# Hybrid block: state-space scan, latent attention, gated merge, expert-choice mixture

A Trainium2 kernel in Tile, and a series of changes to it. Each change is traced through the code, then its result is given.

The kernel normalises and modulates the tokens, projects them block by block through `win`, runs a chunked state-space scan in four groups, adds latent attention, and ends with an expert-choice mixture. TensorE accumulates in PSUM tiles of the tags `pa`, `pg` and `pw`; `mm3` sums three products of high and low float32r parts, made by ScalarE together with VectorE or, for `wqs` and `wos`, GpSimd. `win_load`, `win_prep` and `f_u`, `f_kv`, `f_q` or `f_gate` form a pipeline over four `raw` slots and two `ws` slots. The first half lies inside `tc.manual_schedule()`, which keeps the written order on each engine; afterwards Tile schedules. Data dependencies and slot reuse are ordered by semaphores that Tile derives from the order of the code.

## The inputs

The reference program's inputs, by name, type and shape:

~~~text
x: float32 [1, 512, 1024]
c: float32 [1, 1024]
ctx: float32 [1, 256, 1024]
c_ctx: float32 [1024]
w_ada: float32 [1, 1024, 6144]
b_ada: float32 [1, 6144]
norm1_g: float32 [1, 1024]
norm2_g: float32 [1, 1024]
w_in: float32 [1, 1024, 3232]
q_a_g: float32 [1, 384]
w_qb: float32 [1, 384, 768]
kv_a_g: float32 [1, 256]
w_kvb: float32 [1, 256, 1024]
q_norm_g: float32 [1, 96]
k_norm_g: float32 [1, 96]
w_mla_o: float32 [1, 512, 1024]
ssm_lam_re: float32 [1, 2, 32, 64]
ssm_lam_im: float32 [1, 2, 32, 64]
ssm_log_dt: float32 [1, 2, 32]
ssm_b_re: float32 [1, 2, 32, 64, 16]
ssm_b_im: float32 [1, 2, 32, 64, 16]
ssm_c_re: float32 [1, 2, 32, 16, 64]
ssm_c_im: float32 [1, 2, 32, 16, 64]
ssm_d: float32 [1, 512]
w_glu: float32 [1, 512, 512]
b_glu: float32 [1, 512]
w_ssm_o: float32 [1, 512, 1024]
w_out: float32 [1, 1024, 1024]
w_router: float32 [1, 1024, 16]
w_e_gate: float32 [1, 16, 1024, 2816]
w_e_up: float32 [1, 16, 1024, 2816]
w_e_down: float32 [1, 16, 2816, 1024]
~~~

## The kernel

This version passes the check below. Parts that the changes do not touch are left out, as marked.

~~~python
import math
from contextlib import ExitStack
import concourse.bass as bass
import concourse.tile as tile
from concourse import mybir
from concourse._compat import with_exitstack
F32 = mybir.dt.float32
F32R = mybir.dt.float32r
I32 = mybir.dt.int32
U32 = mybir.dt.uint32
AF = mybir.ActivationFunctionType
ALU = mybir.AluOpType
AX = mybir.AxisListType
PSUM = bass.MemoryType.PSUM
DRAM = bass.MemoryType.DRAM
D = 1024
SEQ = 512
CTX = 256
L = 8
NCX = CTX // L
NXX = SEQ // L
NCH = NCX + NXX
NH = 8
NE = 16
CAP = 64
FF = 2816
EPS = 1e-6
# ... lines 28 to 30 left out
TWO_PI = 2.0 * math.pi
# ... lines 32 to 34 left out
RMAGIC = 12582912.0
GELU_C = math.sqrt(2.0 / math.pi)
PK = {}
_off = 0
for _n, _w in (("c", 8), ("cc", 8), ("bada", 48), ("g1n", 8), ("g2n", 8), ("qag", 3), ("kvag", 2),
               ("bglu", 4), ("sd", 4), ("lre", 32), ("lim", 32), ("ldt", 32), ("gq", 1), ("gk", 1),
               ("grope", 128), ("rcos", 128), ("rsin", 128), ("ident", 128), ("hmask", 16),
               ("stack", 32), ("tok", 4)):
    PK[_n] = (_off, _w)
    _off += _w
NPK = _off
NTRI = 193
NR, NL = 12, 7
RING = "rrrrlll" + "rrl" * 4
MARK = None
@with_exitstack
def hybrid_block(ctx: ExitStack, tc: tile.TileContext, A, out, dbg=None, stop=99):
    nc = tc.nc
    V, S, G, T = nc.vector, nc.scalar, nc.gpsimd, nc.tensor
    dma, dmr = nc.sync.dma_start, G.dma_start
    def pool(name, st=ctx, **kw):
        return st.enter_context(tc.tile_pool(name=name, bufs=kw.pop("bufs", 1), reuse_waits="tile", **kw))
    const = ctx.enter_context(tc.tile_pool(name="const", bufs=1))
    psw = ctx.enter_context(tc.tile_pool(name="psw", bufs=2, space=PSUM))
    psa = ctx.enter_context(tc.tile_pool(name="psa", bufs=2, space=PSUM))
    psg = ctx.enter_context(tc.tile_pool(name="psg", bufs=2, space=PSUM))
    dram = ctx.enter_context(tc.tile_pool(name="dram", bufs=1, space=DRAM))
    cur = {}
    def cst(name, shape, dt=F32, p="const"):
        return (const if p == "const" else cur[p]).tile(shape, dt, name=name, tag=name)
    def tl(p, name, shape, dt=F32):
        return cur[p].tile(shape, dt, name=name, tag=p)
    def sm(name, shape, dt=F32):
        return cur["sml"].tile(shape, dt, name=name, tag="sm")
    def pa(name, shape=(128, 512)):
        return psa.tile(list(shape), F32, name=name, tag="pa")
    def pg(name, shape=(128, 512)):
        return psg.tile(list(shape), F32, name=name, tag="pg")
    def pw(name, shape=(128, 2, 512)):
        return psw.tile(list(shape), F32, name=name, tag="pw")
    def dt_(name, shape, dt=F32):
        return dram.tile(shape, dt, name=name, tag=name)
    def tt(o, a, b, op, e=None):
        (e or V).tensor_tensor(o, a, b, op=op)
    def mul(o, a, b, e=None):
        tt(o, a, b, ALU.mult, e)
    def add(o, a, b, e=None):
        tt(o, a, b, ALU.add, e)
    def sub(o, a, b, e=None):
        tt(o, a, b, ALU.subtract, e)
    def ts(o, a, s1, s2=None, o0=ALU.mult, o1=ALU.add, e=None):
        if s2 is None:
            (e or V).tensor_scalar(o, a, s1, None, op0=o0)
        else:
            (e or V).tensor_scalar(o, a, s1, s2, op0=o0, op1=o1)
    def stt(o, a, s, b, o0, o1, e=None):
        (e or V).scalar_tensor_tensor(o, a, s, b, op0=o0, op1=o1)
    def split(src, hi, lo, scale=1.0, e=None):
        S.activation(hi, src, AF.Copy, scale=scale)
        if scale == 1.0:
            sub(lo, src, hi.bitcast(F32), e)
        else:
            stt(lo, src, scale, hi.bitcast(F32), ALU.mult, ALU.subtract, e)
    def mm3(o, a, b, first, last):
        T.matmul(o, a[0], b[0], start=first, stop=False)
        T.matmul(o, a[0], b[1], start=False, stop=False)
        T.matmul(o, a[1], b[0], start=False, stop=last)
    def rsqrt_g(o, v, shape):
        h = sm("rs_h", shape, I32)
        V.tensor_scalar(h, v.bitcast(I32), 1, None, op0=ALU.logical_shift_right)
        yield
        y = sm("rs_y", shape, I32)
        ts(y, h, -1.0, 1597463007.0)
        y = y.bitcast(F32)
        yield
        t = sm("rs_t", shape)
        for i in range(3):
            mul(t, y, y)
            yield
            stt(t, t, -0.5, v, ALU.mult, ALU.mult)
            yield
            stt(o if i == 2 else y, t, 1.5, y, ALU.add, ALU.mult)
            yield
    def rsqrt(o, v, shape):
        for _ in rsqrt_g(o, v, shape):
            pass
    MARK and MARK("const")
    pk = cst("pk", [128, NPK])
    dma(pk, A["pk"])
    def P(n):
        o, w = PK[n]
        return pk[:, o:o + w]
    ident = P("ident")
    ones = cst("ones", [128, 1])
    V.memset(ones, 1.0)
    acol = cst("acol", [128, 3, 4, 4, 2])
# ... lines 131 to 133 left out
    us = dt_("us", [4, 128, 8, 128])
    gs = dt_("gs", [16, 128, 512])
    kd = dt_("kd", [4, 128, 240])
    ys = dt_("ys", [128, 4, 512])
# ... lines 138 to 144 left out
    ph1 = ctx.enter_context(ExitStack())
    ph1s = ctx.enter_context(ExitStack())
    for n, k in (("dt", 5), ("bt", 1), ("qq", 1), ("zz", 1), ("early", 1), ("ptmp", 2), ("bd", 1), ("kc", 1),
                 ("rt", 1), ("rr", 2), ("xc", 1), ("pt", 2), ("m4", 2), ("uu", 1), ("yb", 1)):
        cur[n] = pool(n, ph1s, bufs=k, side="right")
    cur["hxp"] = pool("hxp", ph1, bufs=5)
    def ada_part(p, k, w):
        for q in range(4):
            T.matmul(p[32 * q:32 * q + 32, :], scv[:, k].rearrange("p s n -> p (s n)"), w[q], start=(k == 0), stop=(k == 7))
    def ada_end(t, p, r):
        S.copy(r, p)
        pc = pg(f"adac{t}", (128, 4, 8))
        for b in range(4):
            T.matmul(pc[:, b, :], r[:, 128 * b:128 * b + 128], ident[:, 0:128:16], start=True, stop=True)
        bc = P("bada")[:, 16 * t:16 * t + 16].rearrange("p (q b) -> p q b", q=4)
        add(acol[:, t], pc.rearrange("p b (q s) -> p q b s", s=2), bc[:, :, :, None].to_broadcast([128, 4, 4, 2]))
        rows[t] = r
    def wada_src(t, kn, kh, q):
        return wada[:, kn * kh:kn * kh + kn, (4 * t + q) * 512:(4 * t + q + 1) * 512]
    MARK and MARK("prologue")
    pha = ph1.enter_context(ExitStack())
    for n, k in (("xx", 4), ("jk", 1)):
        cur[n] = pool(n, pha, bufs=k)
    man = ph1.enter_context(ExitStack())
    man.enter_context(tc.manual_schedule())
    xv = A["x"].rearrange("(c l) d -> c l d", l=L)
    cv = A["ctx"].rearrange("(c l) d -> c l d", l=L)
    X = []
    for j in range(4):
        t = tl("xx", f"X{j}", [NCH, 2, D])
        dma(t[0:NCX], cv[:, 2 * j:2 * j + 2, :])
        dma(t[NCX:NCH], xv[:, 2 * j:2 * j + 2, :])
        X.append(t)
    craw = cst("craw", [128, 2, 32, 16], p="early")
# ... lines 179 to 183 left out
    def wada_load(kh, tags):
        q = 0
        while q < 4:
            n, big = tags.pop(0)
            t = tl(n, f"wada{kh}{q}", [128, 2, 2, 512] if big else [128, 1, 2, 512])
            for i in range(1 + big):
                wt[kh, q] = t[:, i]
                dma(t[:, i], wada_src(0, 2, kh, q))
                q += 1
    wada_load(0, [("hxp", 1), ("hxp", 1)])
    wada_load(1, [("hxp", 1), ("hxp", 1)])
    wada_load(2, [("m4", 0), ("m4", 0), ("rr", 0), ("rr", 0)])
    S.activation(sc2v[:, 0], P("c"), AF.Silu)
    S.activation(sc2v[:, 1], P("cc"), AF.Silu)
    for s in range(2):
        V.tensor_copy(scv[:, :, s, :], sc2v[:, s, :, None].to_broadcast([128, 8, 16]))
    lre, lim = P("lre"), P("lim")
    W32 = [128, 32]
    def rr(*gs):
        gs = list(gs)
        while gs:
            for g in list(gs):
                if next(g, rr) is rr:
                    gs.remove(g)
    def late_by(n, g):
        for _ in range(n):
            yield
        yield from g
    def c32(name):
        return cst(name, W32, p="early")
    def expm1_parts(a, ex, em1):
        k = sm("ek", W32)
        ts(k, a, LOG2E, RMAGIC)
        yield
# ... lines 218 to 234 left out
        for n in range(8, 0, -1):
            stt(t, t, 1.0 / math.factorial(n), f, ALU.add, ALU.mult)
            yield
        mul(t, t, s)
        yield
        add(ex, t, s)
        if em1 is not None:
            stt(em1, s, -1.0, t, ALU.add, ALU.add)
        yield
    MARK and MARK("s5par")
    ssx = cst("ssx", [NCH, L])
    rstd = cst("rstd1", [NCH, L])
    for l in range(L):
        jk = tl("jk", "sqj", [NCH, D])
        S.activation(jk, X[l // 2][:, l % 2, :], AF.Square, accum_out=ssx[:, l:l + 1])
    dtv, za, zb = c32("dtv"), c32("za"), c32("zb")
    ex, em1 = c32("ex"), c32("em1")
    sh, ch, br, ab = c32("sh"), c32("ch"), c32("br"), c32("ab")
    sb, cb = c32("sb"), c32("cb")
# ... lines 254 to 277 left out
    def xnorm(hf):
        l0 = 4 * hf
        vx = sm("vx", [NCH, 4])
        ts(vx, ssx[:, l0:l0 + 4], 1.0 / D, EPS)
        yield
        yield from rsqrt_g(rstd[:, l0:l0 + 4], vx, [NCH, 4])
        for l in range(l0, l0 + 4):
            ts(X[l // 2][:, l % 2, :], X[l // 2][:, l % 2, :], rstd[:, l:l + 1])
            yield
    xt = []
    def xt_half(hf):
        if not hf:
            xt.extend([tl("pt", "xTa", [128, 4, 512]), tl("bt", "xTb", [128, 4, 512])])
        for kp in range(4):
            p = pw("xT")
            pv = p[:, :, 0:4 * NCH].rearrange("p k (l c) -> p k l c", l=4)
            k = 2 * kp
            for kk in range(2):
                for l in range(4):
                    lx = 4 * hf + l
                    T.transpose(pv[:, kk, l, :], X[lx // 2][:, lx % 2, 128 * (k + kk):128 * (k + kk) + 128],
                                ident[0:NCH, 0:NCH])
            S.copy(xt[k // 4][:, k % 4:k % 4 + 2, 256 * hf:256 * hf + 256].rearrange("p k (l c) -> p k l c", l=4),
                   pv[:, :, :, NCX:])
            V.tensor_copy(hc[:, k:k + 2, 128 * hf:128 * hf + 128].rearrange("p k (l c) -> p k l c", l=4),
                          pv[:, :, :, :NCX])
            for _ in range(4):
                yield
    def cmul(o, a, b, shape, mk=None, e=None):
        mk = mk or sm
        u, w = mk("cm_u", shape), mk("cm_w", shape)
        sh2 = [shape[0], 2] + shape[2:]
        mul(u, a, b[:, 0:1].to_broadcast(sh2), e)
        mul(w, a[:, ::-1], b[:, 1:2].to_broadcast(sh2), e)
        sub(o[:, 0], u[:, 0], w[:, 0], e)
        add(o[:, 1], u[:, 1], w[:, 1], e)
    def dtl(name, shape):
        return tl("dt", name, shape)
    def bcm(x, n):
        return x.to_broadcast([128, 2, n, 32])
# ... lines 318 to 350 left out
    def powers2():
# ... lines 352 to 364 left out
        yield
    def rot():
        u, w = sm("nu", W32), sm("nw", W32)
        mul(u, cb, cb)
        mul(w, sb, sb)
        yield
        add(u, u, w)
        yield
        ts(u, u, -0.5, 1.5)
        yield
        mul(e8[:, 0, 0], cb, u)
        mul(e8[:, 0, 1], sb, u)
        yield
        for j in range(9):
            i, o = max(0, j - 3), max(0, j - 2)
            u, w = sm("nu", W32), sm("nw", W32)
            mul(u, e8[:, i, 1], e8[:, i, 1])
            mul(w, e8[:, i, 0], e8[:, i, 1])
            yield
            mul(e8[:, o, 0], e8[:, i, 0], e8[:, i, 0])
            yield
            sub(e8[:, o, 0], e8[:, o, 0], u)
            ts(e8[:, o, 1], w, 2.0, None)
            yield
    def bbar_g():
        inv, t1, t2 = sm("inv", W32), sm("t1", W32), sm("t2", W32)
        mul(t1, lre, lre)
        mul(t2, lim, lim)
        yield
        add(t1, t1, t2)
        yield
        V.reciprocal(inv, t1)
        yield
        mul(t1, nre, lre)
        mul(t2, nim, lim)
        yield
        add(t1, t1, t2)
        yield
        mul(qri[:, 0], t1, inv)
        yield
        mul(t1, nim, lre)
        mul(t2, nre, lim)
        yield
        sub(t1, t1, t2)
        yield
        mul(qri[:, 1], t1, inv)
        yield
        for h in range(2):
            hs_ = slice(16 * h, 16 * h + 16)
            cmul(bbar[:, :, hs_], braw[:, :, hs_], qri[:, :, hs_, None].to_broadcast([128, 2, 16, 16]), [128, 2, 16, 16], dtl)
            yield
    rr(expm1_parts(P("ldt"), dtv, None))
    mul(za, lre, dtv)
    rr(expm1_parts(za, ex, em1), trig(), late_by(5, xnorm(0)))
    S.activation(sh, br, AF.Sin)
    S.activation(ch, ab, AF.Sin)
    rr(xnorm(1), late_by(2, powers2()), late_by(2, powers()), late_by(8, xt_half(0)))
    wada_load(3, [("zz", 0), ("xc", 0), ("xx", 1)])
    pada = pg("ada0")
    for k in range(2):
        ada_part(pada, k, [wt[0, q][:, k] for q in range(4)])
    rr(xt_half(1), rot(), late_by(8, bbar_g()))
    for k in range(2, 8):
        ada_part(pada, k, [wt[k // 2, q][:, k % 2] for q in range(4)])
    PTs, RTs, MTs, BTs, Qs = {}, {}, {}, {}, {}
    SH = [128, 8, 8, 16]
    def lpb(t, ri, gb):
        return t[:, ri, 8 * gb:8 * gb + 8, :, None].to_broadcast(SH)
    def hb(z, ri, gb):
        return z[:, ri, 8 * gb:8 * gb + 8, None, :].to_broadcast(SH)
    def half(z, d):
        return z[:, 4 * d:4 * d + 4]
    def s5_P(gb):
        PT = tl("pt", "PT", [128, 2, 8, 8, 16])
        mul(PT[:, 0], hb(craw, 0, gb), lpb(lt_, 0, gb), G)
        for d in range(2):
            u = tl("ptmp", "pu", [128, 4, 8, 16])
            mul(u, half(hb(craw, 1, gb), d), half(lpb(lt_, 1, gb), d), G)
            add(half(PT[:, 0], d), half(PT[:, 0], d), u, G)
        mul(PT[:, 1], hb(craw, 0, gb), lpb(lt_, 1, gb), G)
        for d in range(2):
            u = tl("ptmp", "pu", [128, 4, 8, 16])
            mul(u, half(hb(craw, 1, gb), d), half(lpb(lt_, 0, gb), d), G)
            sub(half(PT[:, 1], d), half(PT[:, 1], d), u, G)
        PTs[gb] = PT
    def s5_Q(gb):
        Q = tl("qq", "Q", [128, 2, 8, 8, 16])
        for ri in range(2):
            mul(Q[:, ri], hb(bbar, 0, gb), lpb(lq, ri, gb))
            for d in range(2):
                u = tl("dt", "qu", [128, 4, 8, 16])
                mul(u, half(hb(bbar, 1, gb), d), half(lpb(lq, 1 - ri, gb), d))
                tt(half(Q[:, ri], d), half(Q[:, ri], d), u, ALU.add if ri else ALU.subtract)
        Qs[gb] = Q
    def s5_B(gb):
        Q = Qs[gb]
        BT = tl("bt", "BT", [128, 2, 8, 128])
        for dr in range(2):
            for ri in range(2):
                p = pa("pbt", (128, 4, 128))
                for q in range(4):
                    T.transpose(p[:, q, :], Q[:, ri, 4 * dr + q].rearrange("p m h -> p (m h)"), ident)
                S.copy(BT[:, ri, 4 * dr:4 * dr + 4, :], p)
        BTs[gb] = BT
    def s5_bd(gb):
        cs = slice(8 * gb, 8 * gb + 8)
        S.copy(bd[0:64, :, :, 0:16], bbar[0:64, :, cs])
        S.copy(bd[64:128, :, :, 16:32], bbar[64:128, :, cs])
    def s5_K(gb):
        PT = PTs[gb]
        p = pa("pkc2", (128, 2, 8, 16))
        for dr in range(2):
            for ri in range(2):
                for q in range(4):
                    T.matmul(p[32 * q:32 * q + 32, dr], bd[:, ri, 4 * dr + q, :], PT[:, ri, 4 * dr + q],
                             start=(ri == 0), stop=(ri == 1))
        kc = tl("kc", "kc", [128, 15, 16])
        V.tensor_copy(kc[:, 8:15], p[:, 0, 1:8])
        V.tensor_copy(kc[:, 0:7], p[:, 1, 0:7])
        k7 = sm("k7", [128, 16])
        V.tensor_copy(k7, p[:, 0, 0])
        add(k7, k7, p[:, 1, 7])
        stt(kc[:, 7], P("hmask"), P("sd")[:, gb:gb + 1], k7, ALU.mult, ALU.add)
        dma(kd[gb], kc.rearrange("p j h -> p (j h)"))
        M = tl("m4", "M", [128, 4, 2, 128])
        kt = kd[gb]
        for l in range(8):
            dma(M[16 * l:16 * l + 16],
                bass.AP(tensor=kt.tensor, offset=kt.offset + (7 - l) * 16,
                        ap=[[240, 16], [32 * 240, 4], [16 * 240, 2], [1, 128]]))
        MTs[gb] = M
    def s5_R(gb):
        cs = slice(8 * gb, 8 * gb + 8)
        R = tl("rr", "R", [128, 2, 8, NCH])
        G.memset(R[:, 0, :, 0:1], 1.0)
        G.memset(R[:, 1, :, 0:1], 0.0)
        G.tensor_copy(R[:, :, :, 1:2], e8[:, 0, :, cs, None])
        n, j = 2, 1
        while n < NCH:
            e = min(n, NCH - n)
            cmul(R[:, :, :, n:n + e], R[:, :, :, 0:e], e8[:, j, :, cs, None].to_broadcast([128, 2, 8, e]), [128, 2, 8, e],
                 lambda nm, s: tl("ptmp", nm, s), G)
            n, j = n + e, j + 1
        RTs[gb] = R
# ... lines 509 to 512 left out
    pha.close()
    for n, k in (("uf", 1), ("sq", 3), ("gt", 3), ("kr", 1), ("ws", 2), ("raw", 4)):
        cur[n] = pool(n, ph1, bufs=k)
    order = [(f, b) for f, bs in (("u", range(4)), ("g", (0, 1)), ("kv", (0,)), ("g", (2, 3, 4)), ("kv", (1,)),
                                  ("g", (5, 6, 7)), ("q", (0, 1)), ("g", (8, 9)), ("q", (2,)), ("g", range(10, 16)))
             for b in bs]
    base = {"u": 0, "q": 512, "kv": 896, "g": 1184}
    wins, preps = [], {}
    nxt = {"load": 0, "prep": 0}
    def win_load():
        if nxt["load"] < len(order):
            f, b = order[nxt["load"]]
            nxt["load"] += 1
            w = tl("raw", f"win_{f}{b}", [128, 8, 128])
            c = base[f] + 128 * b
            dma(w, win[:, :, c:c + 128])
            wins.append(w)
    def win_prep():
        if nxt["prep"] < len(order):
            fb = order[nxt["prep"]]
            nxt["prep"] += 1
            raw = wins.pop(0)
            ws = tl("ws", "ws", [128, 2, 8, 128], F32R)
            split(raw, ws[:, 0], ws[:, 1])
            preps[fb] = ws, raw
            if fb[0] not in ("u", "kv"):
                win_load()
    for _ in range(4):
        win_load()
    wkr = tl("kr", "wkr", [128, 8, 32])
    dma(wkr, win[:, :, 1152:1184])
    ada_end(0, pada, tl("dt", "adar0", [128, 512]))
    ab1 = cst("ab1", [128, 2, 8, 2])
    c0 = acol[:, 0].rearrange("p (u q) b s -> p u (q b) s", u=2)
    V.tensor_copy(ab1[:, 1], c0[:, 0])
    stt(ab1[:, 0], c0[:, 1], 1.0, P("g1n")[:, :, None].to_broadcast([128, 8, 2]), ALU.add, ALU.mult)
    hx = [[tl("hxp", f"hx{i}{j}", [128, 4, 512], F32R) for j in range(2)] for i in range(2)]
    for k in range(8):
        x = xt[k // 4][:, k % 4, :]
        hi, lo = [hx[i][k // 4][:, k % 4, :] for i in range(2)]
        S.activation(hi, x, AF.Identity, scale=ab1[:, 0, k, 0:1], bias=ab1[:, 1, k, 0:1])
        S.activation(hc[:, k, :], hc[:, k, :], AF.Identity, scale=ab1[:, 0, k, 1:2], bias=ab1[:, 1, k, 1:2])
        h = tl("gt", "hxf", [128, 512])
        ts(h, x, ab1[:, 0, k, 0:1], ab1[:, 1, k, 0:1])
        sub(lo, h, hi.bitcast(F32))
        if k == 0:
            win_prep()
    MARK and MARK("u")
    def hxs(k, tok=slice(0, 512)):
        return [hx[i][k // 4][:, k % 4, tok] for i in range(2)]
    def win_block(f, b):
        ws, raw = preps.pop((f, b))
        p = pg("px")
        for k in range(8):
            mm3(p, [ws[:, i, k, :] for i in range(2)], hxs(k), k == 0, k == 7)
        return p, raw
    def ctx_block(raw):
        p = pg("pc", (128, 256))
        for k in range(8):
            T.matmul(p, raw[:, k, :], hc[:, k, :], start=(k == 0), stop=(k == 7))
        return p
    def f_u(gb):
        p, raw = win_block("u", gb)
        pc = ctx_block(raw)
        win_load()
        return p, pc
    def u_out(gb, p, pc):
        uf = tl("uf", "uf", [128, 8, 128])
        S.copy(uf[:, :, NCX:NCH], p.rearrange("p (l c) -> p l c", l=8))
        pcv = pc.rearrange("p (l c) -> p l c", l=8)
        V.tensor_copy(uf[:, :, 0:NCX], pcv)
        V.tensor_copy(uf[:, :, NCH:128], pcv)
        dma(us[gb], uf)
    later = []
    def sumsq(sq, o, first):
        n = o.shape[1]
        p = pa("pss", (128, n))
        for t in range(n):
            T.matmul(p[:, t:t + 1], sq[:, 128 * t:128 * t + 128], ones, start=True, stop=True)
        if first:
            V.tensor_copy(o, p)
        else:
            add(o, o, p)
    def f_kv(b):
        p, raw = win_block("kv", b)
        pc = ctx_block(raw)
        win_load()
        sq = tl("sq", "kvsq", [128, 768])
# ... lines 601 to 604 left out
        for c, x in ((slice(0, 512), p), (slice(512, 768), pc)):
            S.activation(o[0][:, c], x, AF.Copy, scale=g)
            stt(o[1][:, c], x, g, o[0][:, c].bitcast(F32), ALU.mult, ALU.subtract)
        for i in range(2):
            dma(kvd[i, :, b], o[i].bitcast(F32))
        later.append((sq, msum[:, 0:6], b == 0))
    def f_q(b):
        p, raw = win_block("q", b)
        sq = tl("gt", "qsq", [128, 512])
        S.activation(sq, p, AF.Square)
        g = P("qag")[:, b:b + 1]
        o = [tl("gt", "qao", [128, 512], F32R) for _ in range(2)]
        S.activation(o[0], p, AF.Copy, scale=g)
        stt(o[1], p, g, o[0].bitcast(F32), ALU.mult, ALU.subtract)
        for i in range(2):
            dma(qad[i, :, b], o[i].bitcast(F32))
        later.append((sq, msum[:, 8:12], b == 0))
# ... lines 622 to 640 left out
    def f_gate(b):
        p, _ = win_block("g", b)
        gt = tl("gt", "gt", [128, 512])
        S.activation(gt, p, AF.Tanh, scale=0.5)
        dma(gs[b], gt)
    def s5_U(gb):
        U = tl("uu", "U", [128, 8, 128])
        ut = us[gb]
        for l in range(8):
            dma(U[16 * l:16 * l + 16],
                bass.AP(tensor=ut.tensor, offset=ut.offset + l * 128, ap=[[1024, 16], [16 * 1024, 8], [1, 128]]))
        rt = tl("rt", "rt", [128, 8, NCH])
        S.copy(rt, r8[:, 8 * gb:8 * gb + 8, None].to_broadcast([128, 8, NCH]))
        G.memset(rt[:, :, 0:1], 0.0)
        return U, rt
    def s5_V(gb, U, rt):
        BT, R = BTs[gb], RTs[gb]
# ... lines 658 to 678 left out
        Xc = tl("xc", "Xc", [128, 2, 8, NXX])
        lo, hi = NCX - 1, NCH - 1
        for ri in range(2):
            a, b = tl("dt", "xa_", [128, 8, NXX]), tl("dt", "xb_", [128, 8, NXX])
            mul(a, z[:, ri, :, lo:hi], R[:, 0, :, lo:hi])
            mul(b, z[:, 1 - ri, :, lo:hi], R[:, 1, :, lo:hi])
# ... lines 685 to 688 left out
    def s5_Y(gb, U, Xc):
        PT, M = PTs[gb], MTs[gb]
        py = pa("py", (128, 4, 128))
        for q in range(4):
            for g2 in range(2):
                T.matmul(py[64 * g2:64 * g2 + 64, q, :], U[:, 4 * g2 + q, NCX:NCH], M[:, q, g2, :], start=True, stop=False)
            for dr in range(2):
                for ri in range(2):
                    for g2 in range(2):
                        gs_ = slice(64 * g2, 64 * g2 + 64)
                        xx = Xc[gs_, ri, 4 * dr + q, :]
                        T.matmul(py[gs_, q, :], xx, PT[gs_, ri, 4 * dr + q].rearrange("p m h -> p (m h)"),
                                 start=False, stop=(dr == 1 and ri == 1))
        yb = tl("yb", "yb", [128, 8, 4, 16])
        S.copy(yb, py.rearrange("p q (l h) -> p l q h", l=8))
        return yb
    def s5_T(gb, yb):
        pt = pa("pyT", (128, 8, 64))
        for l in range(8):
            for g2 in range(2):
                gs_ = slice(64 * g2, 64 * g2 + 64)
                T.matmul(pt[gs_, l, :], yb[gs_, l].rearrange("p q h -> p (q h)"), ident[gs_, gs_], start=True, stop=True)
        y = pt.rearrange("p l c -> p (l c)")
        t = tl("gt", "gl", [128, 512])
        S.activation(t, y, AF.Square)
        return t, y
    def s5_out(gb, t, y):
        ts(t, t, 0.044715, 1.0)
        mul(t, t, y)
        S.activation(t, t, AF.Tanh, scale=GELU_C)
        yo = tl("gt", "yo", [128, 512])
        stt(yo, t, 1.0, y, ALU.add, ALU.mult)
        dma(ys[:, gb], yo)
    MARK and MARK("s5+gates")
    ff = {"g": f_gate, "kv": f_kv, "q": f_q}
    fill = [fb for fb in order if fb[0] != "u"]
    def run_late():
        while later:
            sumsq(*later.pop(0))
    def fill_one():
        f, b = fill.pop(0)
        n = list(later)
        ff[f](b)
        for x in n:
            later.remove(x)
            sumsq(*x)
    win_prep()
    s5_Q(0)
    o = f_u(0)
    win_prep()
    u_out(0, *o)
    us_ = {0: s5_U(0)}
    o = f_u(1)
    s5_B(0)
    win_prep()
    u_out(1, *o)
    o = f_u(2)
    s5_bd(0)
    s5_K(0)
    s5_P(1)
    s5_R(1)
    win_prep()
    u_out(2, *o)
    o = f_u(3)
    win_prep()
    u_out(3, *o)
    for gb in range(4):
        U, rt = us_.pop(gb)
        Xc = s5_V(gb, U, rt)
        fill_one()
        fill_one()
        win_prep()
        win_prep()
        if gb < 3:
            s5_Q(gb + 1)
# ... lines 764 to 773 left out
        s5_out(gb, t, y)
        win_prep()
        if gb == 1:
            f_kr()
        fill_one()
        if gb < 3:
            s5_K(gb + 1)
            s5_B(gb + 1)
            win_prep()
    ph1s.close()
    cur["b8r"] = pool("b8r", bufs=NR, side="right")
    def b8(name, shape, dt=F32, r="r"):
        return tl("b8" + r, name, shape, dt)
    def m4(name, shape, dt=F32):
        return tl("m4", name, shape, dt)
    def l2(name, shape, dt=F32):
        return tl("l2", name, shape, dt)
    def wload(name, k0, kn, c0, cn):
        w = b8(name, [128, kn, cn])
        dma(w, A[name].rearrange("(k p) n -> p k n", p=128)[:, k0:k0 + kn, c0:c0 + cn])
        return w
    def wsplit(w, kn, n):
        s = b8("ws", [128, 2, kn, n], F32R)
        split(w, s[:, 0], s[:, 1])
        return s
# ... lines 799 to 809 left out
    def t_wkv():
        split(wkv, wkvs[0], wkvs[1])
    def t_wg():
        sst["wg"] = [wsplit(wgl[:, :, 256 * i:256 * i + 256], 4, 256) for i in range(2)]
    def t_ysp(j):
        s = b8("ysp", [128, 2, 2, 512], F32R)
        split(yg[:, 2 * j:2 * j + 2], s[:, 0], s[:, 1])
        for i in range(2):
            ysp.append([s[:, 0, i], s[:, 1, i]])
# ... lines 819 to 855 left out
    tail = [(), (t_wkv,), (t_wg,), (t_ysp, 0), (t_ysp, 1)]
    while fill:
        win_prep()
        fill_one()
        f = tail.pop(0) if tail else ()
        if f:
            f[0](*f[1:])
    run_late()
    man.close()
    ph1.close()
    cur["late"] = pool("late")
    g2bc = cst("g2bc", [128, 512], p="late")
    for n, k in (("l2", 5), ("m4", 6), ("b8l", NL)):
        cur[n] = pool(n, bufs=k)
    MARK and MARK("kv")
    vt = [b8(f"v{i}", [128, 3, 512], r="rl"[i]) for i in range(2)]
    kT = [b8(f"kT{i}", [96, 2, 768], r="l") for i in range(4)]
    def f_k(t0, n_=2):
        pss = []
        ssk = sm("ssk", [128, n_, 8])
        for t in range(t0, t0 + n_):
            ps = pw("pkv", (128, 2, 4, 128))
            pss.append(ps)
            for n in range(2):
                for k in range(2):
                    mm3(ps[:, n].rearrange("p a b -> p (a b)"), [kvs[i][:, k, 128 * t:128 * t + 128] for i in range(2)],
                        [wkvs[i][:, k, 512 * n:512 * n + 512] for i in range(2)], k == 0, k == 1)
            sq = l2("ksq", [128, 8, 64])
            pf = ps.rearrange("p n h e -> p (n h) e")
            S.activation(sq, pf[:, :, 0:64], AF.Square)
            V.tensor_reduce(ssk[:, t - t0], sq, AX.X, ALU.add)
            ts(ssk[:, t - t0], ssk[:, t - t0], r2[:, t:t + 1], sskr[:, t:t + 1])
            S.activation(vt[t // 3][:, t % 3, :].rearrange("p (h e) -> p h e", h=8), pf[:, :, 64:128], AF.Copy,
                         scale=rkv[:, t:t + 1])
        yield
        rk = sm("rk", [128, n_, 8])
        rsqrt(rk, ssk, [128, n_, 8])
        rkn = sm("rkn", [128, n_, 8])
        mul(rkn, rk, rkv[:, t0:t0 + n_, None].to_broadcast([128, n_, 8]))
        kts = []
        for t in range(t0, t0 + n_):
            i = t - t0
            pf = pss[i].rearrange("p n h e -> p (n h) e")
            kt_ = m4("ktok", [128, 8, 96])
            mul(kt_[:, :, 0:64], pf[:, :, 0:64], rkn[:, i, :, None].to_broadcast([128, 8, 64]))
            mul(kt_[:, :, 64:96], kro[:, t, None, :].to_broadcast([128, 8, 32]),
                rk[:, i, :, None].to_broadcast([128, 8, 32]), G)
            kts.append(kt_)
        yield
        for t in range(t0, t0 + n_):
            for n in range(2):
                p = pa("pkt", (96, 4, 128))
                for h in range(4):
                    T.transpose(p[:, h, :], kts[t - t0][:, 4 * n + h, :], ident)
                for hh in range(2):
                    S.copy(kT[2 * n + hh][:, :, 128 * t:128 * t + 128], p[:, 2 * hh:2 * hh + 2])
        yield
    qst = {}
# ... lines 914 to 982 left out
    def f_wss(b):
        if b % 4 == 0:
            sst["wso"] = wload("w_ssm_o", 0, 4, 128 * b, 512)
        c = 256 * ((b % 4) // 2)
        sst["nws"] = wsplit(sst["wso"][:, :, c:c + 256], 4, 256)
    def f_sso(b):
        if b % 4 == 0:
            mres.append(b8("mres", [128, 4, 512]))
        if b % 2 == 0:
            sst["wss"] = sst["nws"]
        if b % 2 == 1 and b < 7:
            f_wss(b + 1)
        c = 128 * (b % 2)
        p = pg("pso")
        for k in range(4):
            mm3(p, [sst["wss"][:, i, k, c:c + 128] for i in range(2)], gsp[k], k == 0, k == 3)
        g1 = l2("g1", [128, 512])
        dma(g1, gs[b])
        stt(mres[b // 4][:, b % 4, :], g1, 1.0, p, ALU.add, ALU.mult)
    def step(g, *fs):
        next(g, None)
        for f in fs:
            f[0](*f[1:])
    def run(*fs):
        for f in fs:
            f[0](*f[1:])
# ... lines 1009 to 1019 left out
    step(g)
    g, g2 = f_qt(0), f_qt(2)
    step(g, (f_sso, 4))
    step(g)
    step(g2, (f_sso, 5))
    step(g)
    step(g2, (f_sso, 6), (f_sso, 7))
    step(g2)
    qT = qst["T"]
    MARK and MARK("attention")
    asp = []
    wt = {}
    def wada_tiles(g):
        wt[g] = [b8("wada", [128, 4, 512]) for _ in range(4)]
        for q in range(4):
            dma(wt[g][q], wada_src(1 + g // 2, 4, g % 2, q))
    wada_tiles(0)
    for hp in range(4):
        pT = []
        for hh in range(2):
            h = 2 * hp + hh
            pTx = b8("pTx", [128, 4, 512])
            pTc = m4("pTc", [128, 2, 512])
            pT.append((pTx, pTc))
            for t in range(4):
# ... lines 1045 to 1050 left out
                V.tensor_reduce(mx, p[:, 0:768], AX.X, ALU.max, negate=True)
                pr = m4("pr", [128, 768])
                sm_ = sm("sum", [128, 1])
                S.activation(pr, p[:, 0:768], AF.Exp, bias=mx, accum_out=sm_)
# ... lines 1055 to 1058 left out
                for kt_ in range(6):
                    T.transpose(p2[:, kt_] if kt_ < 4 else p3[:, kt_ - 4], pr[:, 128 * kt_:128 * kt_ + 128], ident)
                S.copy(pTx[:, :, 128 * t:128 * t + 128], p2)
                V.tensor_copy(pTc[:, :, 128 * t:128 * t + 128], p3)
        po = pg("po")
# ... lines 1064 to 1071 left out
        asp.append([asp_[:, i, hp % 2] for i in range(2)])
        S.copy(asp[hp][0], po)
        sub(asp[hp][1], po, asp[hp][0].bitcast(F32))
        ta = 1 + hp // 2
        if hp % 2 == 0:
# ... lines 1077 to 1081 left out
        if hp % 2:
            ada_end(ta, pd, l2(f"adar{ta}", [128, 512]))
        if hp == 1:
            g1bc = cst("g1bc", [128, 1024], p="late")
            bg1 = m4("bg1", [128, 1024])
            dma(bg1, bass.AP(tensor=A["b_ada"].tensor, offset=2 * D, ap=[[0, 128], [1, D]]))
            for h in range(2):
# ... lines 1089 to 1092 left out
        if hp == 3:
            bg2 = l2("bg2", [128, 512])
            for h in range(2):
                dma(bg2[64 * h:64 * h + 64],
                    bass.AP(tensor=A["b_ada"].tensor, offset=5 * D + 512 * h, ap=[[0, 64], [1, 512]]))
            p = pg("pg2")
            for h in range(2):
                T.matmul(p[64 * h:64 * h + 64, :], ident[:, 64 + 32 * h:65 + 32 * h].to_broadcast([128, 64]), rows[2],
                         start=True, stop=True)
            add(g2bc, p, bg2)
            ab2 = cst("ab2", [128, 2, 8], p="late")
            V.tensor_copy(ab2[:, 1], acol[:, 1, 2:4, :, 0].rearrange("p q b -> p (q b)"))
            stt(ab2[:, 0], acol[:, 2, 0:2, :, 0].rearrange("p q b -> p (q b)"), 1.0, P("g2n"), ALU.add, ALU.mult)
    MARK and MARK("merge")
    mh = [[b8(f"mT{i}{j}", [128, 4, 512], F32R, "l") for i in range(2)] for j in range(2)]
    mh = [[mh[j][i] for j in range(2)] for i in range(2)]
    for b in range(8):
        if b % 4 == 0:
            wmo = wload("w_mla_o", 0, 4, 128 * b, 512)
        if b % 2 == 0:
            c = 256 * ((b % 4) // 2)
            wms = wsplit(wmo[:, :, c:c + 256], 4, 256)
        c = 128 * (b % 2)
        p2 = pg("pmo")
        for k in range(4):
            mm3(p2, [wms[:, i, k, c:c + 128] for i in range(2)], asp[k], k == 0, k == 3)
        g2 = l2("g2", [128, 512])
        dma(g2, gs[8 + b])
        stt(g2, g2, 1.0, p2, ALU.add, ALU.mult)
        add(g2, g2, mres[b // 4][:, b % 4, :])
        split(g2, mh[0][b // 4][:, b % 4, :], mh[1][b // 4][:, b % 4, :])
    MARK and MARK("output project")
    wo = {}
    for n in range(2):
        for kh in range(2):
            w = wload("w_out", 4 * kh, 4, 512 * n, 512)
            s = [b8("wos", [128, 4, 512], F32R) for _ in range(2)]
            split(w, s[0], s[1], e=G)
            wo[kh, n] = s
    wr = cst("wr", [128, 8, 16], p="late")
    dma(wr, A["w_router"].rearrange("(k p) n -> p k n", p=128))
# ... lines 1134 to 1141 left out
    xl = A["x"].rearrange("(c l) d -> l c d", l=L)
    xms = [m4(f"xm{t}", [128, 1024]) for t in range(4)]
    for t in range(4):
        for i in range(2):
# ... lines 1146 to 1152 left out
    for n in range(2):
        for t in range(4):
# ... lines 1155 to 1158 left out
            xm = xms[t][:, 512 * n:512 * n + 512]
            xg = l2("xg1", [128, 512])
            mul(xg, ps, g1bc[:, 512 * n:512 * n + 512])
            add(xm, xm, xg)
            S.activation(xg, xm, AF.Square, accum_out=ss[:, n, t:t + 1])
            p2 = pw("pxt", (128, 4, 128))
            for k in range(4):
                T.transpose(p2[:, k, :], xm[:, 128 * k:128 * k + 128], ident)
            xt_ = l2("xmT", [128, 4, 128])
            S.copy(xt_, p2)
            prt = pa("prt", (128, 16))
            for k in range(4):
# ... lines 1171 to 1187 left out
            V.reciprocal(rc_, es)
            ts(ee, ee, rc_)
            pt_ = pa("prtT", (16, 128))
            T.transpose(pt_, ee, ident)
            V.tensor_copy(aff.rearrange("e (c l) -> e l c", l=L)[:, 2 * t:2 * t + 2, :],
                          pt_.rearrange("e (l c) -> e l c", l=2))
            for i in range(2):
                dma(ov[2 * t + i], xm[64 * i:64 * i + 64])
            S.activation(xm, xm, AF.Copy, scale=rs2)
    MARK and MARK("expert choice")
    av = aff
    for r in range(8):
        m8 = sm("m8", [16, 8])
        V.max(m8, av)
        nx = l2("affn", [16, 512])
        V.match_replace(nx, m8, av, -1.0)
        av = nx
    avl = av.rearrange("e (c l) -> e l c", l=L)
    p = pa("psel", (128, 4, 16))
    for l in range(L):
        h = 64 * (l % 2)
        T.matmul(p[h:h + 64, l // 2, :], avl[:, l, :], ident[0:16, 0:16], start=True, stop=True)
    sel = cst("sel", [128, 4, 16], p="late")
    ts(sel, p, -1.0, o0=ALU.is_equal)
    p = pa("pslot", (128, 4, 16))
    T.matmul(p, tri[:, 0:128], sel, start=True, stop=False)
    for t in range(1, 4):
        T.matmul(p[:, t:4], ones.to_broadcast([128, 128]), sel[:, 0:4 - t], start=False, stop=(t == 3))
    slot = cst("slot", [128, 4, 16], p="late")
    mul(slot, sel, p)
    MARK and MARK("experts")
    if stop < 1:
        return
    o2 = out.rearrange("t (h d) -> (t h) d", h=2)
    chunks = [(512 * i, 512) for i in range(5)] + [(2560, 256)]
    nring = [0]
    def ring(name, shape):
        nring[0] += 1
        return b8(name, shape, r=RING[(nring[0] - 1) % (NR + NL)])
    def gather(e):
        oh = l2("oh", [128, 4, 64])
        tt(oh, tri[:, None, 128:192].to_broadcast([128, 4, 64]), slot[:, :, e:e + 1].to_broadcast([128, 4, 64]),
           ALU.is_equal)
        px = pg("pxg")
        for t in range(4):
            for h in range(2):
                T.matmul(px[64 * h:64 * h + 64, :], oh[:, t], xms[t][:, 512 * h:512 * h + 512],
                         start=(t == 0), stop=(t == 3))
        xg = l2("xg", [128, 512])
        S.copy(xg, px)
        pt_ = pa("pxt", (128, 4, 2, 64))
        for b in range(4):
            T.transpose(pt_[:, b].rearrange("p h c -> p (h c)"), xg[:, 128 * b:128 * b + 128], ident)
        xe = l2("xe", [128, 8, 64])
        for h in range(2):
            xk = xe[:, 4 * h:4 * h + 4]
# ... lines 1244 to 1261 left out
        def load_gu(f0, fn):
            r = []
            kn = 2048 // fn
            for w, nm in ((wg, "wg"), (wu, "wu")):
                for k0 in range(0, 8, kn):
                    t = ring(nm, [128, kn, fn])
                    dma(t, w[:, k0:k0 + kn, f0:f0 + fn])
                    r += [t[:, k] for k in range(kn)]
            return r
        def load_d(f0, fn):
            r = []
            for b in range(f0 // 128, (f0 + fn) // 128, 2):
                t = ring("wd", [128, 2, 1024])
                dma(t, wd[:, b:b + 2, :])
                r += [t[:, 0], t[:, 1]]
            return r
# ... lines 1278 to 1292 left out
        def down(hT, td, f0):
            for b, w in enumerate(td):
                for h in range(2):
                    T.matmul(po[64 * h:64 * h + 64, :], hT[:, b, :], w[:, 512 * h:512 * h + 512],
                             start=(f0 == 0 and b == 0), stop=(f0 + 128 * b == FF - 128))
# ... lines 1298 to 1315 left out
def layout(inputs):
# ... lines 1317 to 1320 left out
    def put(n, v):
        o, w = PK[n]
        pk[:v.shape[0], o:o + w] = v
    def cols(v):
        return np.ascontiguousarray(v.reshape(-1, 128).T)
    def ssm(v):
        rest = v.shape[3:]
        v = v.reshape((2, 4, 2, 4, 64) + rest)
        v = np.moveaxis(v, (2, 4, 1, 0, 3), (0, 1, 2, 3, 4))
        return np.ascontiguousarray(v).reshape((128, 32) + rest)
# ... lines 1331 to 1358 left out
    put("hmask", np.tile(np.eye(16, dtype=f32), (8, 1)))
    put("stack", np.tile(np.eye(32, dtype=f32), (4, 1)))
    def ct(v):
        return ssm(np.swapaxes(v, -1, -2))
# ... lines 1363 to 1374 left out
def kernel(**inputs):
# ... lines 1376 to 1382 left out
    for name, a in layout(inputs).items():
        arrays["in_" + name] = a
        args[name] = nc.dram_tensor("in_" + name, a.shape, _mybir.dt.from_np(a.dtype), kind="ExternalInput").ap()
    out = nc.dram_tensor("out_0", (SEQ, D), F32, kind="ExternalOutput").ap()
# ... lines 1387 to 1391 left out
~~~

## The check

Each version is built for the chip and then run in the instruction-level simulator with its race detector on. The run must end, and the outputs must be finite and agree with the reference within bounds. A version can fail by a data race (a PSUM bank conflict among them), a semaphore race, a deadlock, NaN or inf, wrong values, a read of memory that it has not written, or a refusal by the build. The simulator fills memory that was never written with NaN and refuses most reads of bytes that still belong to an earlier tile. Tile gives a tile its slot at its first write; tiles of one tag take their slots in the order in which the code first writes them, while other ready work may be reordered; a deadlock over slots is found when the kernel is built.

## Change 1, to the kernel above

This one passes the check and is taken as given; some later changes start from it.

~~~diff
--- before.py
+++ after.py
@@ -151,8 +151,10 @@
     def ada_part(p, k, w):
         for q in range(4):
             T.matmul(p[32 * q:32 * q + 32, :], scv[:, k].rearrange("p s n -> p (s n)"), w[q], start=(k == 0), stop=(k == 7))
-    def ada_end(t, p, r):
+    def ada_end(t, p, r, then=None):
         S.copy(r, p)
+        if then:
+            then()
         pc = pg(f"adac{t}", (128, 4, 8))
         for b in range(4):
             T.matmul(pc[:, b, :], r[:, 128 * b:128 * b + 128], ident[:, 0:128:16], start=True, stop=True)
@@ -161,7 +163,6 @@
         rows[t] = r
     def wada_src(t, kn, kh, q):
         return wada[:, kn * kh:kn * kh + kn, (4 * t + q) * 512:(4 * t + q + 1) * 512]
-    MARK and MARK("prologue")
     pha = ph1.enter_context(ExitStack())
     for n, k in (("xx", 4), ("jk", 1)):
         cur[n] = pool(n, pha, bufs=k)
@@ -241,7 +242,6 @@
         if em1 is not None:
             stt(em1, s, -1.0, t, ALU.add, ALU.add)
         yield
-    MARK and MARK("s5par")
     ssx = cst("ssx", [NCH, L])
     rstd = cst("rstd1", [NCH, L])
     for l in range(L):
@@ -533,15 +533,18 @@
             nxt["prep"] += 1
             raw = wins.pop(0)
             ws = tl("ws", "ws", [128, 2, 8, 128], F32R)
-            split(raw, ws[:, 0], ws[:, 1])
+            S.activation(ws[:, 0], raw, AF.Copy)
             preps[fb] = ws, raw
+            if fb == ("u", 0):
+                return
+            sub(ws[:, 1], raw, ws[:, 0].bitcast(F32))
             if fb[0] not in ("u", "kv"):
                 win_load()
     for _ in range(4):
         win_load()
     wkr = tl("kr", "wkr", [128, 8, 32])
     dma(wkr, win[:, :, 1152:1184])
-    ada_end(0, pada, tl("dt", "adar0", [128, 512]))
+    ada_end(0, pada, tl("dt", "adar0", [128, 512]), win_prep)
     ab1 = cst("ab1", [128, 2, 8, 2])
     c0 = acol[:, 0].rearrange("p (u q) b s -> p u (q b) s", u=2)
     V.tensor_copy(ab1[:, 1], c0[:, 0])
@@ -556,8 +559,8 @@
         ts(h, x, ab1[:, 0, k, 0:1], ab1[:, 1, k, 0:1])
         sub(lo, h, hi.bitcast(F32))
         if k == 0:
-            win_prep()
-    MARK and MARK("u")
+            ws, raw = preps["u", 0]
+            sub(ws[:, 1], raw, ws[:, 0].bitcast(F32))
     def hxs(k, tok=slice(0, 512)):
         return [hx[i][k // 4][:, k % 4, tok] for i in range(2)]
     def win_block(f, b):
@@ -580,8 +583,8 @@
         uf = tl("uf", "uf", [128, 8, 128])
         S.copy(uf[:, :, NCX:NCH], p.rearrange("p (l c) -> p l c", l=8))
         pcv = pc.rearrange("p (l c) -> p l c", l=8)
-        V.tensor_copy(uf[:, :, 0:NCX], pcv)
-        V.tensor_copy(uf[:, :, NCH:128], pcv)
+        S.copy(uf[:, :, 0:NCX], pcv)
+        S.copy(uf[:, :, NCH:128], pcv)
         dma(us[gb], uf)
     later = []
     def sumsq(sq, o, first):
@@ -719,7 +722,6 @@
         yo = tl("gt", "yo", [128, 512])
         stt(yo, t, 1.0, y, ALU.add, ALU.mult)
         dma(ys[:, gb], yo)
-    MARK and MARK("s5+gates")
     ff = {"g": f_gate, "kv": f_kv, "q": f_q}
     fill = [fb for fb in order if fb[0] != "u"]
     def run_late():
@@ -739,16 +741,16 @@
     u_out(0, *o)
     us_ = {0: s5_U(0)}
     o = f_u(1)
-    s5_B(0)
     win_prep()
     u_out(1, *o)
+    s5_B(0)
     o = f_u(2)
     s5_bd(0)
+    win_prep()
+    u_out(2, *o)
     s5_K(0)
     s5_P(1)
     s5_R(1)
-    win_prep()
-    u_out(2, *o)
     o = f_u(3)
     win_prep()
     u_out(3, *o)
@@ -865,9 +867,8 @@
     ph1.close()
     cur["late"] = pool("late")
     g2bc = cst("g2bc", [128, 512], p="late")
-    for n, k in (("l2", 5), ("m4", 6), ("b8l", NL)):
+    for n, k in (("l2", 5), ("m4", 4), ("b8l", NL)):
         cur[n] = pool(n, bufs=k)
-    MARK and MARK("kv")
     vt = [b8(f"v{i}", [128, 3, 512], r="rl"[i]) for i in range(2)]
     kT = [b8(f"kT{i}", [96, 2, 768], r="l") for i in range(4)]
     def f_k(t0, n_=2):
@@ -1026,7 +1027,6 @@
     step(g2, (f_sso, 6), (f_sso, 7))
     step(g2)
     qT = qst["T"]
-    MARK and MARK("attention")
     asp = []
     wt = {}
     def wada_tiles(g):
@@ -1103,7 +1103,6 @@
             ab2 = cst("ab2", [128, 2, 8], p="late")
             V.tensor_copy(ab2[:, 1], acol[:, 1, 2:4, :, 0].rearrange("p q b -> p (q b)"))
             stt(ab2[:, 0], acol[:, 2, 0:2, :, 0].rearrange("p q b -> p (q b)"), 1.0, P("g2n"), ALU.add, ALU.mult)
-    MARK and MARK("merge")
     mh = [[b8(f"mT{i}{j}", [128, 4, 512], F32R, "l") for i in range(2)] for j in range(2)]
     mh = [[mh[j][i] for j in range(2)] for i in range(2)]
     for b in range(8):
@@ -1121,7 +1120,6 @@
         stt(g2, g2, 1.0, p2, ALU.add, ALU.mult)
         add(g2, g2, mres[b // 4][:, b % 4, :])
         split(g2, mh[0][b // 4][:, b % 4, :], mh[1][b // 4][:, b % 4, :])
-    MARK and MARK("output project")
     wo = {}
     for n in range(2):
         for kh in range(2):
@@ -1194,7 +1192,6 @@
             for i in range(2):
                 dma(ov[2 * t + i], xm[64 * i:64 * i + 64])
             S.activation(xm, xm, AF.Copy, scale=rs2)
-    MARK and MARK("expert choice")
     av = aff
     for r in range(8):
         m8 = sm("m8", [16, 8])
@@ -1215,7 +1212,6 @@
         T.matmul(p[:, t:4], ones.to_broadcast([128, 128]), sel[:, 0:4 - t], start=False, stop=(t == 3))
     slot = cst("slot", [128, 4, 16], p="late")
     mul(slot, sel, p)
-    MARK and MARK("experts")
     if stop < 1:
         return
     o2 = out.rearrange("t (h d) -> (t h) d", h=2)
~~~

## Change 2, to the kernel above

~~~diff
--- before.py
+++ after.py
@@ -151,8 +151,10 @@
     def ada_part(p, k, w):
         for q in range(4):
             T.matmul(p[32 * q:32 * q + 32, :], scv[:, k].rearrange("p s n -> p (s n)"), w[q], start=(k == 0), stop=(k == 7))
-    def ada_end(t, p, r):
+    def ada_end(t, p, r, then=None):
         S.copy(r, p)
+        if then:
+            then()
         pc = pg(f"adac{t}", (128, 4, 8))
         for b in range(4):
             T.matmul(pc[:, b, :], r[:, 128 * b:128 * b + 128], ident[:, 0:128:16], start=True, stop=True)
@@ -199,12 +201,14 @@
         V.tensor_copy(scv[:, :, s, :], sc2v[:, s, :, None].to_broadcast([128, 8, 16]))
     lre, lim = P("lre"), P("lim")
     W32 = [128, 32]
-    def rr(*gs):
+    def rr(*gs, n=1000):
         gs = list(gs)
-        while gs:
+        while gs and n:
+            n -= 1
             for g in list(gs):
                 if next(g, rr) is rr:
                     gs.remove(g)
+        return gs
     def late_by(n, g):
         for _ in range(n):
             yield
@@ -423,7 +427,7 @@
     pada = pg("ada0")
     for k in range(2):
         ada_part(pada, k, [wt[0, q][:, k] for q in range(4)])
-    rr(xt_half(1), rot(), late_by(8, bbar_g()))
+    gens = rr(xt_half(1), rot(), late_by(8, bbar_g()), n=30)
     for k in range(2, 8):
         ada_part(pada, k, [wt[k // 2, q][:, k % 2] for q in range(4)])
     PTs, RTs, MTs, BTs, Qs = {}, {}, {}, {}, {}
@@ -533,15 +537,18 @@
             nxt["prep"] += 1
             raw = wins.pop(0)
             ws = tl("ws", "ws", [128, 2, 8, 128], F32R)
-            split(raw, ws[:, 0], ws[:, 1])
+            S.activation(ws[:, 0], raw, AF.Copy)
             preps[fb] = ws, raw
+            if fb == ("u", 0):
+                return
+            sub(ws[:, 1], raw, ws[:, 0].bitcast(F32))
             if fb[0] not in ("u", "kv"):
                 win_load()
     for _ in range(4):
         win_load()
     wkr = tl("kr", "wkr", [128, 8, 32])
     dma(wkr, win[:, :, 1152:1184])
-    ada_end(0, pada, tl("dt", "adar0", [128, 512]))
+    ada_end(0, pada, tl("dt", "adar0", [128, 512]), win_prep)
     ab1 = cst("ab1", [128, 2, 8, 2])
     c0 = acol[:, 0].rearrange("p (u q) b s -> p u (q b) s", u=2)
     V.tensor_copy(ab1[:, 1], c0[:, 0])
@@ -556,7 +563,9 @@
         ts(h, x, ab1[:, 0, k, 0:1], ab1[:, 1, k, 0:1])
         sub(lo, h, hi.bitcast(F32))
         if k == 0:
-            win_prep()
+            ws, raw = preps["u", 0]
+            sub(ws[:, 1], raw, ws[:, 0].bitcast(F32))
+    rr(*gens)
     MARK and MARK("u")
     def hxs(k, tok=slice(0, 512)):
         return [hx[i][k // 4][:, k % 4, tok] for i in range(2)]
~~~

The change caps the `rr` run of `xt_half(1)`, `rot` and `bbar_g` at 30 rounds, finishes the remainder after the `hx` loop, and splits the first `win_prep` into an early copy and a later subtraction. Two things are to be checked: whether every `e8` entry is final before the first `s5_R` reads it, and whether `ws[:, 1]` is written before `win_block("u", 0)` reads it.

`rot` yields 4 times before its loop and 3 times in each of nine passes, 31 in all. `o = max(0, j - 2)` gives index 6 only at `j == 8`. Rounds 29 and 30 of `rr` form `u`, `w` and `mul(e8[:, o, 0], ...)`; `sub(e8[:, o, 0], e8[:, o, 0], u)` and `ts(e8[:, o, 1], w, 2.0, None)` belong to round 31. With `n=30` they move to `rr(*gens)`, behind the `hx` loop.

`s5_R` raises `n` from 2 to 96 with `j` from 1 to 6, so its last `cmul` takes `e8[:, 6]`. `s5_V(0, ...)` needs `RTs[0]`, and the printed calls behind `rr(*gens)` start at `s5_R(1)`: group 0 is built ahead of it. There `b[:, 0:1]` is an unfinished square, a wrong value in written memory that the read check does not see, and `b[:, 1:2]` of entry 6 has no writer yet. The read of `e8` hits unwritten memory.

`ws[:, 1]` is sound: its `sub` at `k == 0` precedes `f_u(0)`.

Verdict: it reads memory that it has not written, or goes out of bounds.

Result: the version read memory that it had not written, or went out of bounds.

~~~text
RuntimeError: Attempt to read data for sbuf tensor e8_219 (id: 55) accessed memory that's uninitialized
~~~

## Change 3, on top of change 1

~~~diff
--- before.py
+++ after.py
@@ -44,9 +44,8 @@
     _off += _w
 NPK = _off
 NTRI = 193
-NR, NL = 12, 7
-RING = "rrrrlll" + "rrl" * 4
-MARK = None
+NR, NL = 13, 7
+RING = "rrrrlllrrrrrllllrrrr"
 @with_exitstack
 def hybrid_block(ctx: ExitStack, tc: tile.TileContext, A, out, dbg=None, stop=99):
     nc = tc.nc
@@ -118,7 +117,6 @@
     def rsqrt(o, v, shape):
         for _ in rsqrt_g(o, v, shape):
             pass
-    MARK and MARK("const")
     pk = cst("pk", [128, NPK])
     dma(pk, A["pk"])
     def P(n):
~~~

The change raises `NR` from 12 to 13, replaces `RING` with a 20-letter string, and removes `MARK` and its `"const"` call. Two things are to be checked: whether thirteen `b8r` slots fit in SBUF beside the `ph1` pools and, later, `l2`, `m4` and `b8l`, and whether `RING` matches `NR + NL` so that each `ring` tile's slot is freed by readers that can run before its first write.

A `b8` slot holds 2048 fp32 columns, 8 KiB; `m4` slots take 4 KiB and `l2` slots 2 KiB. The late pools need 13×8 + 7×8 + 4×4 + 5×2 = 186 KiB. The kernel above, with 12, 7, 6 and 5, needs 96 + 56 + 24 + 10 = 186 KiB as well. Earlier, `b8r` opens behind `ph1s.close()`, beside `hxp` 40, `uf` 4, `sq` 9, `gt` 6, `kr` 1, `ws` 16 and `raw` 16 KiB. That is 92 + 104 = 196 KiB, about 199 with `pk`, which leaves some 9 KiB of the roughly 208 KiB that the Trainium skill's SBUF page calls usable for the other small `const` and `sml` tiles.

The string has 4 + 5 + 4 = 13 letters `r` and 3 + 4 = 7 letters `l`, so `% (NR + NL)` indexes 0 to 19. In steady state ring tile n has the tag of tile n−20, one further back than before, while the loads keep their order. First-cycle tiles displace earlier stages' tiles, whose readers precede the first `ring` call. A 512-wide chunk uses four gate and up tiles and two `wd` tiles, six of twenty. Each slot's readers can run first.

Verdict: it passes the check.

Result: the version passed the check.

## Change 4, on top of change 1

~~~diff
--- before.py
+++ after.py
@@ -163,6 +163,7 @@
         rows[t] = r
     def wada_src(t, kn, kh, q):
         return wada[:, kn * kh:kn * kh + kn, (4 * t + q) * 512:(4 * t + q + 1) * 512]
+    MARK and MARK("prologue")
     pha = ph1.enter_context(ExitStack())
     for n, k in (("xx", 4), ("jk", 1)):
         cur[n] = pool(n, pha, bufs=k)
@@ -242,6 +243,7 @@
         if em1 is not None:
             stt(em1, s, -1.0, t, ALU.add, ALU.add)
         yield
+    MARK and MARK("s5par")
     ssx = cst("ssx", [NCH, L])
     rstd = cst("rstd1", [NCH, L])
     for l in range(L):
@@ -561,6 +563,7 @@
         if k == 0:
             ws, raw = preps["u", 0]
             sub(ws[:, 1], raw, ws[:, 0].bitcast(F32))
+    MARK and MARK("u")
     def hxs(k, tok=slice(0, 512)):
         return [hx[i][k // 4][:, k % 4, tok] for i in range(2)]
     def win_block(f, b):
@@ -722,6 +725,7 @@
         yo = tl("gt", "yo", [128, 512])
         stt(yo, t, 1.0, y, ALU.add, ALU.mult)
         dma(ys[:, gb], yo)
+    MARK and MARK("s5+gates")
     ff = {"g": f_gate, "kv": f_kv, "q": f_q}
     fill = [fb for fb in order if fb[0] != "u"]
     def run_late():
@@ -746,11 +750,11 @@
     s5_B(0)
     o = f_u(2)
     s5_bd(0)
-    win_prep()
-    u_out(2, *o)
     s5_K(0)
     s5_P(1)
     s5_R(1)
+    win_prep()
+    u_out(2, *o)
     o = f_u(3)
     win_prep()
     u_out(3, *o)
@@ -867,8 +871,9 @@
     ph1.close()
     cur["late"] = pool("late")
     g2bc = cst("g2bc", [128, 512], p="late")
-    for n, k in (("l2", 5), ("m4", 4), ("b8l", NL)):
+    for n, k in (("l2", 5), ("m4", 6), ("b8l", NL)):
         cur[n] = pool(n, bufs=k)
+    MARK and MARK("kv")
     vt = [b8(f"v{i}", [128, 3, 512], r="rl"[i]) for i in range(2)]
     kT = [b8(f"kT{i}", [96, 2, 768], r="l") for i in range(4)]
     def f_k(t0, n_=2):
@@ -1027,6 +1032,7 @@
     step(g2, (f_sso, 6), (f_sso, 7))
     step(g2)
     qT = qst["T"]
+    MARK and MARK("attention")
     asp = []
     wt = {}
     def wada_tiles(g):
@@ -1103,6 +1109,7 @@
             ab2 = cst("ab2", [128, 2, 8], p="late")
             V.tensor_copy(ab2[:, 1], acol[:, 1, 2:4, :, 0].rearrange("p q b -> p (q b)"))
             stt(ab2[:, 0], acol[:, 2, 0:2, :, 0].rearrange("p q b -> p (q b)"), 1.0, P("g2n"), ALU.add, ALU.mult)
+    MARK and MARK("merge")
     mh = [[b8(f"mT{i}{j}", [128, 4, 512], F32R, "l") for i in range(2)] for j in range(2)]
     mh = [[mh[j][i] for j in range(2)] for i in range(2)]
     for b in range(8):
@@ -1120,6 +1127,7 @@
         stt(g2, g2, 1.0, p2, ALU.add, ALU.mult)
         add(g2, g2, mres[b // 4][:, b % 4, :])
         split(g2, mh[0][b // 4][:, b % 4, :], mh[1][b // 4][:, b % 4, :])
+    MARK and MARK("output project")
     wo = {}
     for n in range(2):
         for kh in range(2):
~~~

The change moves `win_prep()` and `u_out(2, *o)` back behind `s5_K(0)`, `s5_P(1)` and `s5_R(1)`, returns the late `m4` pool to six slots, and restores most `MARK` lines. Two things are to be checked: whether the `px` and `pc` tiles of `f_u(2)` keep their `pg` slots until `u_out` has read them, and whether six `m4` slots fit in SBUF beside `b8r`, `b8l` and `l2`.

`f_u(2)` leaves `px` and `pc` in both `pg` slots. `s5_K(0)` takes its PSUM from `pa`, and `s5_P(1)` and `s5_R(1)` compute on GpSimd. The next `pg` tile is `px` of `f_u(3)`, behind `u_out(2, *o)`, and Tile holds its first matmul until the `S.copy` reads that free a `pg` slot are done. Ahead of those copies stands the activation of `win_prep()` for `("g", 0)`. It needs the `ws` slot of `("u", 2)`, whose last readers are the matmuls of `f_u(2)`, already issued. Its `win_load` finds `raw` holding `u3`, `g0`, `g1` and `kv0`; the copy and `sub` just issued release `g0`. No step waits for `f_u(3)`.

For SBUF, a `b8` slot is 8 KiB, an `m4` slot 4 KiB and an `l2` slot 2 KiB. The late pools take 12×8 + 7×8 + 6×4 + 5×2 = 186 KiB. The kernel above opens the same pools with the same counts and tile shapes and passes, so six slots fit. `MARK` is `None`, so the marker lines call nothing.

Verdict: it passes the check.

Result: the version passed the check.

## Change 5, on top of change 4

~~~diff
--- before.py
+++ after.py
@@ -750,6 +750,8 @@
     s5_B(0)
     o = f_u(2)
     s5_bd(0)
+    win_prep()
+    u_out(2, *o)
     s5_K(0)
     s5_P(1)
     s5_R(1)
@@ -1200,6 +1202,7 @@
             for i in range(2):
                 dma(ov[2 * t + i], xm[64 * i:64 * i + 64])
             S.activation(xm, xm, AF.Copy, scale=rs2)
+    MARK and MARK("expert choice")
     av = aff
     for r in range(8):
         m8 = sm("m8", [16, 8])
@@ -1220,6 +1223,7 @@
         T.matmul(p[:, t:4], ones.to_broadcast([128, 128]), sel[:, 0:4 - t], start=False, stop=(t == 3))
     slot = cst("slot", [128, 4, 16], p="late")
     mul(slot, sel, p)
+    MARK and MARK("experts")
     if stop < 1:
         return
     o2 = out.rearrange("t (h d) -> (t h) d", h=2)
~~~

The change inserts a `win_prep()` and a `u_out(2, *o)` before `s5_K(0)`, keeps the existing pair after `s5_R(1)`, and adds two `MARK` lines. Two things are to be checked: whether the later `win_prep` can get one of the two `ws` slots before `f_u(3)` has read its own `ws` tile, and whether `px` and `pc` of `f_u(2)` remain valid for the second `u_out`.

The calls prepare blocks in `order`: `u0` inside `ada_end`, `u1` ahead of `f_u(0)`, `u2` behind it, `u3` behind `f_u(1)`. The new call behind `f_u(2)` prepares `g0` in the slot of `u2`. Both `ws` slots now hold `u3`, read by `f_u(3)`, and `g0`, read by `f_gate(0)`; both readers stand further down. The call behind `s5_R(1)` wants a third tile, for `g1`.

`o` still names `px` and `pc` of `f_u(2)`, so the second `u_out` reads valid data. As their last reader it also keeps both `pg` slots taken until its `S.copy` lines run. Under `tc.manual_schedule()` those copies stand behind the activation for `g1`, and the Trainium skill's PSUM page gives ScalarE a strict FIFO queue.

The circle closes. The activation waits for the `ws` slot of `u3`. That needs the matmuls of `f_u(3)`, whose `px` finds 0 of 2 `pg` slots free. These wait for the second `u_out`, queued behind the activation. The same call's `win_load` also finds `raw` full with `u3`, `g1`, `kv0` and `g2`. The build meets a deadlock.

Verdict: it deadlocks.

Result: the version deadlocked.

~~~text
DeadlockException: Deadlock detected!
Tile px_1037 (needed by I-1038, InstMatmult from kernel.py::99) is waiting for a slot of tag 'pg' of pool 'psg' (bufs=2); all of that tag's slots are held by pc_915, px_890.
Tile ws_1027 (needed by I-1028, InstActivation from kernel.py::538) is waiting for a slot of tag 'ws' (without tag= or offset=, a tile's tag is its name) of pool 'ws' (bufs=2); all of that tag's slots are held by ws_857, ws_928.
Tile win_g3_1030 (needed by I-1031, InstDMACopy from kernel.py::530) is waiting for a slot of tag 'raw' of pool 'raw' (bufs=4); all of that tag's slots are held by win_g1_855, win_g2_931, win_kv0_924, win_u3_685.
If the tiles on a line above must be live at the same time, raise bufs= for their tag or give some of them another tag.
  line 1395, in kernel: with _tile.TileContext(nc) as tc:
~~~
